# A change to a kernel

A Trainium2 kernel in Tile. Each change is traced through the code before it is run; then its result is given, and at the end why.

## The inputs

From the reference program:

~~~python
D_MODEL = 2048
BATCH = 1
SEQ = 256
DEPTH = 1
CHUNK = 64
HEAD_DIM = 64
D_SSD = D_MODEL
D_RWKV = D_MODEL
D_MIX = D_SSD + D_RWKV
SSD_HEADS = D_SSD // HEAD_DIM
SSD_GROUPS = 4
SSD_HPG = SSD_HEADS // SSD_GROUPS
SSD_STATE = 128
CONV_WIDTH = 4
D_XBC = D_SSD + 2 * SSD_GROUPS * SSD_STATE
RWKV_HEADS = D_RWKV // HEAD_DIM
DECAY_LORA = 96
AAA_LORA = 96
GATE_LORA = 256
D_RWKV_IN = 3 * D_RWKV + DECAY_LORA + AAA_LORA + GATE_LORA
D_IN = D_SSD + D_XBC + SSD_HEADS + D_RWKV_IN
D_FF = -(-8 * D_MODEL // (3 * 256)) * 256
RMS_EPS = 1e-6
GATED_NORM_EPS = 1e-5
GN_EPS = 64e-5
kernel_name = "hymba_style_ssd_rwkv7_hybrid_block"
_first_inputs = setup_inputs
_narrow_inputs = setup_inputs
~~~

The reference program's inputs, by name, type and shape:

~~~text
x: float32 [1, 256, 2048]
norm1_g: float32 [1, 2048]
w_in: float32 [1, 2048, 11744]
ssd_conv_w: float32 [1, 4, 3072]
ssd_conv_b: float32 [1, 3072]
ssd_dt_bias: float32 [1, 32]
ssd_A_log: float32 [1, 32]
ssd_D: float32 [1, 32]
ssd_norm_g: float32 [1, 2048]
rwkv_mu: float32 [1, 6592]
rwkv_w0: float32 [1, 2048]
rwkv_w2: float32 [1, 96, 2048]
rwkv_a0: float32 [1, 2048]
rwkv_a2: float32 [1, 96, 2048]
rwkv_g2: float32 [1, 256, 2048]
rwkv_k_k: float32 [1, 2048]
rwkv_k_a: float32 [1, 2048]
rwkv_r_k: float32 [1, 2048]
rwkv_gn_w: float32 [1, 2048]
rwkv_gn_b: float32 [1, 2048]
w_out: float32 [1, 4096, 2048]
norm2_g: float32 [1, 2048]
w_gate: float32 [1, 2048, 5632]
w_up: float32 [1, 2048, 5632]
w_down: float32 [1, 5632, 2048]
norm_f_g: float32 [2048]
~~~

## The kernel

This version passes the check below. Parts that the changes do not touch are left out, as marked.

~~~python
import heapq
from collections import deque
from contextlib import ExitStack
import concourse.bass as bass
import concourse.tile as tile
from concourse import mybir
from concourse.masks import make_identity
from concourse._compat import with_exitstack
F32 = mybir.dt.float32
F32R = mybir.dt.float32r
AF = mybir.ActivationFunctionType
ALU = mybir.AluOpType
AX = mybir.AxisListType
P = 128
T = 256
# ... lines 16 to 27 left out
class Side:
# ... lines 29 to 32 left out
    def at(self, tick, fn):
        heapq.heappush(self.q, (self.clock + tick, self.n, fn))
# ... lines 35 to 38 left out
    def tick(self):
        self.clock += 1
        while self.q and self.q[0][0] <= self.clock:
            heapq.heappop(self.q)[2]()
# ... lines 43 to 46 left out
def tile_hybrid_block(ctx: ExitStack, tc: tile.TileContext, x, norm1_g, w_in, conv_w, conv_b, dt_bias, A_log, D_skip,
                      ssd_norm_g, mu, w0, w2, a0, a2, g2, k_k, k_a, r_k, gn_w, gn_b, w_out, norm2_g, w_gate, w_up,
                      w_down, norm_f_g, out):
    nc = tc.nc
    PS = bass.MemoryType.PSUM
    x = x[0]
    out = out[0]
    w_in, conv_w, w2, a2, g2 = w_in[0], conv_w[0], w2[0], a2[0], g2[0]
    w_out, w_gate, w_up, w_down = w_out[0], w_gate[0], w_up[0], w_down[0]
    const = ctx.enter_context(tc.tile_pool(name="const", bufs=1))
    big = ctx.enter_context(tc.tile_pool(name="big", bufs=1))
    wpool = ctx.enter_context(tc.tile_pool(name="wpool", bufs=3))
    mm = ctx.enter_context(tc.tile_pool(name="mm", bufs=4, space=PS))
    mx = ctx.enter_context(tc.tile_pool(name="mx", bufs=4, space=PS))
    dram = ctx.enter_context(tc.tile_pool(name="dram", bufs=2, space=bass.MemoryType.DRAM))
    side = Side()
    def mmt(name):
        return mm.tile([P, 2, T], F32, name=name, tag="mm")
    def mxt(name):
        return mx.tile([P, 512], F32, name=name, tag="mx")
    def bc(ap, n):
        return ap.unsqueeze(ap.ndim).broadcast_to(list(ap.shape) + [n])
    h = big.tile([P, 2, D], F32, name="h")
    xv = x.rearrange("(b p) d -> p b d", p=P)
    ident = const.tile([P, P], F32, name="ident")
    make_identity(nc, ident)
    def constcol(val, name):
        t = const.tile([P, 1], F32, name=name)
        nc.vector.memset(t, val)
        return t
# ... lines 77 to 82 stand in the diff
    init = init_st.enter_context(tc.tile_pool(name="init", bufs=1))
    rown = init.tile([16, P], F32, name="rown")
    nc.sync.dma_start(out=rown, in_=norm1_g[0].rearrange("(r c) -> r c", c=P))
    for b in range(2):
        for n in range(2):
            nc.sync.dma_start(out=h[:, b, n * 1024:(n + 1) * 1024], in_=xv[:, b, n * 1024:(n + 1) * 1024])
    rows = [init.tile([P, P], F32, name=f"rows{i}") for i in range(3)]
    def load_rows(i, r0, vec, n):
        nc.gpsimd.dma_start(out=rows[i][r0:r0 + n], in_=vec.rearrange("(r c) -> r c", c=P))
    nc.vector.memset(rows[1], 0.0)
    nc.vector.memset(rows[2], 0.0)
    N2, NS, CB, GD, WD, AD = 0, 16, 32, 56, 58, 59
    load_rows(1, N2, norm2_g[0], 16)
    load_rows(1, NS, ssd_norm_g[0], 16)
    load_rows(1, CB, conv_b[0], 24)
    load_rows(1, GD, mu[0, 6336:6592], 2)
    nc.gpsimd.dma_start(out=rows[1][WD:WD + 1, 0:96], in_=mu[0:1, 6144:6240])
    nc.gpsimd.dma_start(out=rows[1][AD:AD + 1, 0:96], in_=mu[0:1, 6240:6336])
    MU, W0, A0, KK, KA, RK = 0, 48, 64, 80, 96, 112
    load_rows(0, MU, mu[0, 0:6144], 48)
    for r0, v in ((W0, w0), (A0, a0), (KK, k_k), (KA, k_a), (RK, r_k)):
        load_rows(0, r0, v[0], 16)
    for j in range(4):
        load_rows(2, 24 * j, conv_w[j], 24)
    colN = const.tile([P, 16], F32, name="colN")
    ps = mxt("ps_cols")
    nc.tensor.transpose(out=ps[:, :16], in_=rown, identity=ident[:16, :16])
# ... lines 110 to 116 stand in the diff
        nc.scalar.copy(hi, raw)
        nc.vector.tensor_tensor(lo, raw, hi.bitcast(F32), ALU.subtract)
        return hi, lo
    uh = ul = None
    ssq = [const.tile([P, 2, 4], F32, name=f"ssq{i}") for i in range(3)]
    rstd = [const.tile([P, 2], F32, name=f"rstd{i}") for i in range(3)]
    def square(i, pool, b, n, eng):
        src = h[:, b, n * 512:(n + 1) * 512]
        acc = ssq[i][:, b, n:n + 1]
        if eng == "act":
            nc.scalar.activation(pool.tile([P, 512], F32, name="sq_a"), src, AF.Square, accum_out=acc)
        else:
            nc.vector.scalar_tensor_tensor(pool.tile([P, 512], F32, name="sq_v"), src, 1.0, src, ALU.mult, ALU.mult,
                                           accum_out=acc)
    def finish(i, b):
        r = rstd[i][:, b:b + 1]
        nc.vector.tensor_reduce(r, ssq[i][:, b], axis=AX.X, op=ALU.add)
        nc.scalar.activation(r, r, AF.Sqrt, bias=eps6, scale=1.0 / D)
        nc.vector.reciprocal(r, r)
        return r
    def to_channels(i, gcol, pool):
        nonlocal uh, ul
        uh = big.tile([P, KT, T], F32R, name="uh")
        ul = big.tile([P, KT, T], F32R, name="ul")
        for n in range(4):
            xn = []
            for b in range(2):
                t = pool.tile([P, 512], F32, name="n_x", bufs=4)
                nc.vector.tensor_scalar(t, h[:, b, n * 512:(n + 1) * 512], rstd[i][:, b:b + 1], None, ALU.mult)
                xn.append(t)
            for k2 in range(2):
                ps = mxt("ps_n").rearrange("p (a t) -> p a t", a=2)
# ... lines 149 to 152 left out
                for j in range(2):
                    k = 4 * n + 2 * k2 + j
                    g = gcol[:, k:k + 1]
                    nc.scalar.activation(uh[:, k], ps[:, j], AF.Copy, scale=g)
                    nc.vector.scalar_tensor_tensor(ul[:, k], ps[:, j], g, uh[:, k].bitcast(F32), ALU.mult,
                                                   ALU.subtract)
    def load_a(w, cols, k0):
        raw = wpool.tile([P, 4, 256], F32, name="raw", tag="raw", bufs=4)
        wv = w.rearrange("(k p) c -> p k c", p=P)
        for at, n, c in cols:
            nc.sync.dma_start(out=raw[:, :, at:at + n], in_=wv[:, k0:k0 + 4, c:c + n])
        return raw
    def gemm_a(w, cols, name):
        ps = mmt(name)
        for k0 in range(0, KT, 4):
# ... lines 168 to 177 left out
            side.tick()
        return ps
    def gemm_b(w, r0, c0, acts, name):
        ps = [mmt(name).rearrange("p a t -> p (a t)") for _ in range(2)]
        n = len(acts)
        wv = w[r0:r0 + n * P, c0:c0 + 512].rearrange("(k p) c -> p k c", p=P)
        for k0 in range(0, n, 2):
            raw = wpool.tile([P, 2, 512], F32, name="raw", tag="raw", bufs=4)
            nc.sync.dma_start(out=raw, in_=wv[:, k0:k0 + 2])
            hi, lo = split(raw)
            for k in range(2):
                kt = k0 + k
                first, last = kt == 0, kt == n - 1
                ah, al = acts[kt]
                for b in range(2):
                    s = slice(b * P, (b + 1) * P)
                    nc.tensor.matmul(ps[b], ah[:, s], hi[:, k], start=first, stop=False)
                    nc.tensor.matmul(ps[b], ah[:, s], lo[:, k], start=False, stop=False)
                    nc.tensor.matmul(ps[b], al[:, s], hi[:, k], start=False, stop=last)
            side.tick()
        return ps
    def add_out(w, r0, ys, then=None):
        acts = [(yh[:, k], yl[:, k]) for yh, yl in ys for k in range(2)]
        for n in range(4):
            ps = gemm_b(w, r0, n * 512, acts, "ps_o")
            for b in range(2):
                d = h[:, b, n * 512:(n + 1) * 512]
                nc.vector.tensor_tensor(d, ps[b], d, ALU.add)
                if then is not None:
                    then(b, n)
    for b in range(2):
        for n in range(4):
            square(0, init, b, n, ("act", "vec")[n % 2])
        finish(0, b)
    to_channels(0, colN, init)
# ... lines 213 to 219 stand in the diff
    nc.gpsimd.affine_select(out=trimask, in_=trimask, compare_op=ALU.is_ge, fill=0.0, base=0, pattern=[[1, P]],
                            channel_multiplier=-1)
    mask2 = const.tile([P, 2, 64], F32, name="mask2")
    nc.gpsimd.memset(mask2, 1.0)
    for hh in range(2):
        for s in range(2):
            m = mask2[hh * 64:(hh + 1) * 64, s]
            nc.gpsimd.affine_select(out=m, in_=m, compare_op=ALU.is_gt if s == 0 else ALU.is_ge, fill=0.0,
                                    base=0, pattern=[[1, 64]], channel_multiplier=-1)
    sel = const.tile([P, 2, P], F32, name="sel")
    nc.vector.memset(sel, 0.0)
    for s in range(2):
        for hh in range(2):
            a = hh * 64
            nc.vector.tensor_tensor(sel[:, s, a + 32 * s:a + 32 * s + 32], ident[:, a:a + 32], ident[:, a + 32:a + 64],
                                    ALU.add)
    bmask = const.tile([P, 4], F32, name="bmask")
    nc.vector.tensor_reduce(bmask, ident[:, 0:64].rearrange("p (b t) -> p b t", t=16), axis=AX.X, op=ALU.add)
    bm2 = const.tile([P, 4], F32, name="bm2")
    nc.vector.tensor_reduce(bm2, ident[:, 64:128].rearrange("p (b t) -> p b t", t=16), axis=AX.X, op=ALU.add)
    nc.vector.tensor_tensor(bmask, bmask, bm2, ALU.add)
    pmask = const.tile([P, 2], F32, name="pmask")
    nc.vector.tensor_tensor(pmask, bmask[:, 0:2], bmask[:, 2:4], ALU.add)
    hmask = const.tile([P, 2], F32, name="hmask")
    nc.vector.tensor_tensor(hmask, bmask[:, 0:4:2], bmask[:, 1:4:2], ALU.add)
    msk16 = const.tile([P, 32], F32, name="msk16")
    nc.vector.memset(msk16, 0.0)
    nc.vector.tensor_copy(msk16[:, 0:16], pmask[:, 1:2].broadcast_to([P, 16]))
    smask = const.tile([P, 8, 64], mybir.dt.bfloat16, name="smask")
    nc.vector.memset(smask, 1.0)
    nc.vector.memset(smask[:, :, 0:1], 0.0)
    omA = const.tile([P, 48], F32, name="omA")
    nc.vector.tensor_scalar(omA, colA[:, MU:MU + 48], -1.0, 1.0, ALU.mult, ALU.add)
    omB = const.tile([P, 4], F32, name="omB")
    nc.vector.tensor_scalar(omB, colB[:, GD:GD + 4], -1.0, 1.0, ALU.mult, ALU.add)
    hwa = const.tile([P, 48], F32, name="hwa")
    nc.vector.tensor_scalar(hwa[:, 0:32], colA[:, W0:W0 + 32], 0.5, None, ALU.mult)
    nc.vector.tensor_scalar(hwa[:, 32:48], colA[:, KA:KA + 16], 0.5, None, ALU.mult)
    oka = const.tile([P, 16], F32, name="oka")
    nc.vector.tensor_scalar(oka, hwa[:, 32:48], -1.0, 1.0, ALU.mult, ALU.add)
    lora = ctx.enter_context(tc.tile_pool(name="lora", bufs=1))
    wd_t = lora.tile([96, T], F32, name="wd_t")
    ad_t = lora.tile([96, T], F32, name="ad_t")
    gd_t = lora.tile([P, 2, T], F32, name="gd_t")
    dt_c = lora.tile([P, T], F32, name="dt_c")
    def shift(dst, ps, om, m, n=P):
        nc.scalar.activation(dst, ps, AF.Copy, scale=om)
        nc.vector.scalar_tensor_tensor(dst[:, 1:], ps[:, :T - 1], m, dst[:, 1:], ALU.mult, ALU.add)
    ps = gemm_a(w_in, [(0, 96, CWD), (96, 32, CDT), (128, 128, CAD)], "ps_l0")
# ... lines 269 to 272 left out
    ps = gemm_a(w_in, [(0, 256, CGD)], "ps_l1")
    for j in range(2):
        shift(gd_t[:, j], ps[:, j], omB[:, j:j + 1], colB[:, GD + j:GD + j + 1])
    nc.scalar.activation(gd_t, gd_t, AF.Tanh, scale=0.5)
    nc.vector.tensor_scalar(gd_t, gd_t, 0.5, 0.5, ALU.mult, ALU.add)
    ssdc = ctx.enter_context(tc.tile_pool(name="ssdc", bufs=1))
# ... lines 279 to 283 left out
    cs_d = dram.tile([32, T], F32, name="cs_d", bufs=1)
    def dt_steps():
# ... lines 286 to 288 left out
        def s1():
            ps = mxt("ps_dt")
            for b in range(2):
                nc.tensor.transpose(out=ps[:, b * P:(b + 1) * P], in_=dt_c[:, b * P:(b + 1) * P], identity=ident)
            pv = ps[:, :T].rearrange("p (b c) -> p b c", b=2)[:, :, 96:128]
            nc.vector.tensor_tensor(v[0], pv, dtb[:, 0].unsqueeze(1).broadcast_to(mid), ALU.add)
            nc.scalar.activation(nA, dtb[:, 1], AF.Exp)
            nc.vector.scalar_tensor_tensor(v[1], v[0], -1.0, v[0], ALU.mult, ALU.max)
            nc.scalar.activation(v[1], v[1], AF.Exp, scale=-1.0)
            nc.vector.tensor_scalar(v[2], v[1], 2.0, None, ALU.add)
            nc.vector.reciprocal(v[2], v[2])
            nc.vector.tensor_tensor(v[1], v[1], v[2], ALU.mult)
            nc.vector.tensor_tensor(v[2], v[1], v[1], ALU.mult)
        def s2():
            nc.vector.tensor_scalar(v[3], v[2], 1.0 / 17, 1.0 / 15, ALU.mult, ALU.add)
            for c in (13, 11, 9, 7, 5, 3, 1):
                nc.vector.tensor_tensor(v[3], v[3], v[2], ALU.mult)
                nc.vector.tensor_scalar(v[3], v[3], 1.0 / c, None, ALU.add)
            nc.vector.scalar_tensor_tensor(v[3], v[3], 2.0, v[1], ALU.mult, ALU.mult)
            nc.vector.scalar_tensor_tensor(dt, v[0], 0.0, v[3], ALU.max, ALU.add)
            nc.vector.tensor_tensor(v[0], dt, nA.unsqueeze(1).broadcast_to(mid), ALU.mult)
            nc.vector.tensor_scalar(v[0], v[0], -1.0, None, ALU.mult)
        def s3():
            ps = mxt("ps_cs")
            ps2 = mxt("ps_cs2")
# ... lines 314 to 317 left out
            cst = pp.tile([32, T], F32, name="cst", tag="tmp", bufs=1)
            nc.vector.tensor_copy(cst, ps2[:32, :T])
            nc.sync.dma_start(out=cs_d, in_=cst)
        return [s1, s2, s3]
    side.spread(dt_steps(), 0, 4)
    ypool = ctx.enter_context(tc.tile_pool(name="ypool", bufs=2))
    est = ExitStack()
    rp = est.enter_context(tc.tile_pool(name="rp", bufs=1))
    pst = ExitStack()
    pp = pst.enter_context(tc.tile_pool(name="pp", bufs=1, side="right"))
    yq = deque()
    NCH = 8
    def rwkv_pair(pi, st):
        cb0 = 2 * pi
        def tl(name, shape=(P, 2, T), bufs=1, tag=None):
            return rp.tile(list(shape), F32, name=name, tag=tag or name, bufs=bufs)
        def pl(name, shape=(P, 2, T), bufs=1):
            return pp.tile(list(shape), F32, name=name, tag=name, bufs=bufs)
        def col(c, base, j):
            return c[:, base + cb0 + j:base + cb0 + j + 1]
        def ch(t):
            return t.rearrange("p b (c t) -> p (b c) t", c=4)
        def load():
            c0 = cb0 * P
            st["w2"] = pl("w2s", (96, 256))
            st["a2"] = pl("a2s", (96, 256))
            nc.sync.dma_start(out=st["w2"], in_=w2[:, c0:c0 + 256])
            nc.sync.dma_start(out=st["a2"], in_=a2[:, c0:c0 + 256])
        def load2():
            c0 = cb0 * P
            st["g2"] = tl("g2s", (P, 2, 256))
            nc.sync.dma_start(out=st["g2"], in_=g2[:, c0:c0 + 256].rearrange("(k p) c -> p k c", p=P))
            st["gnw"] = tl("gnw", (P, 2, 64))
            st["gnb"] = tl("gnb", (P, 2, 64))
            for t, src in ((st["gnw"], gn_w), (st["gnb"], gn_b)):
                s = src[0, c0:c0 + 256].rearrange("(b h v) -> h b v", h=2, v=64)
                for hh in range(2):
                    nc.sync.dma_start(out=t[hh * 64:(hh + 1) * 64], in_=s[hh].partition_broadcast(64))
        def decay():
            ps = mxt("ps_lw").rearrange("p (b t) -> p b t", b=2)
            th = pl("th")
            for j in range(2):
# ... lines 360 to 366 stand in the diff
            pr = pl("pr", (P, NCH, 65))
            nc.gpsimd.memset(pr[:, :, 0:1], 1.0)
            nc.scalar.activation(pr[:, :, 1:65], ch(cst), AF.Exp, scale=-DECAY)
            pin = pl("pin")
            nc.scalar.activation(pin, cst, AF.Exp, scale=DECAY)
            pt = tl("pt", (P, NCH), 3)
            nc.vector.tensor_copy(pt, pr[:, :, 64])
            st["pr"], st["pin"], st["pt"] = pr, pin, pt
        def rate():
            ps = mxt("ps_la").rearrange("p (b t) -> p b t", b=2)
            ta = pl("ta")
            for j in range(2):
                nc.tensor.matmul(ps[:, j], st["a2"][:, j * P:(j + 1) * P], ad_t, start=True, stop=True)
            for j in range(2):
                nc.scalar.activation(ta[:, j], ps[:, j], AF.Tanh, bias=col(hwa, 16, j), scale=0.5)
            st["ta"] = ta
        def keys():
            k, ta = st["k"], st["ta"]
# ... lines 385 to 392 stand in the diff
            q, kp, ta, pin = (st[n] for n in ("q", "kp", "ta", "pin"))
            nc.vector.scalar_tensor_tensor(ta, ta, 1.0, q, ALU.add, ALU.mult)
            bt = tl("bt")
            nc.vector.tensor_tensor(bt, ta, pin, ALU.mult)
            kt = tl("kt")
            nc.vector.tensor_tensor(kt, kp, pin, ALU.mult)
            st["bt"], st["kt"] = bt, kt
        def keysum():
            red = tl("red", (P, 2, NCH, 2), 2)
            sq = pl("tmp")
            nc.scalar.activation(sq, st["q"], AF.Square)
            headsum(red[:, 0], sq)
            st["red"] = red
        def headsum(dst, src):
            tr = pl("tmp2", (P, NCH, 64))
            nc.vector.transpose(tr.rearrange("p c t -> p (c t)"), src.rearrange("p b t -> p (b t)"))
            nc.vector.tensor_reduce(dst.rearrange("p c s -> p (c s)"),
                                    tr.rearrange("p c (s t) -> p (c s) t", t=32), axis=AX.X, op=ALU.add)
        def recept():
            ar = tl("ar", (P, NCH, 2, 64), 2)
            nc.vector.tensor_tensor(ar[:, :, 0], ch(st["q"]), st["pr"][:, :, 0:64], ALU.mult)
            nc.vector.tensor_tensor(ar[:, :, 1], ch(st["r"]), st["pr"][:, :, 1:65], ALU.mult)
            st["ar"] = ar
        def sums():
            red, r, kp = st["red"], st["r"], st["kp"]
            rk = pl("tmp")
            for j in range(2):
                nc.vector.scalar_tensor_tensor(rk[:, j], r[:, j], col(colA, RK, j), kp[:, j], ALU.mult, ALU.mult)
            headsum(red[:, 1], rk)
            ps = mxt("ps_sum")
# ... lines 423 to 425 left out
            nn = tl("nn", (P, NCH), 3)
            nc.vector.tensor_scalar(nn, po[:, 0], 1e-24, -2.0, ALU.max, ALU.mult)
            nc.vector.reciprocal(nn, nn)
            bon = tl("bon", (P, NCH), 3)
            nc.vector.tensor_copy(bon, po[:, 1])
            st["nn"], st["bon"] = nn, bon
        def hd(t, hh):
            return t[hh * 64:(hh + 1) * 64]
        def swap(dst, src, tmp):
# ... lines 435 to 439 left out
            for hh in range(2):
                for a in range(2):
                    p0, p1 = hh * 64 + 32 * a, hh * 64 + 32 * (1 - a)
                    nc.scalar.copy(dv[p0:p0 + 32, :, 1 - a], tv[p1:p1 + 32, :, a])
        def tok(name, key):
            def f():
                src = st[key]
                st[name] = tl(name, (P, NCH, 64), 2)
                swap(st[name], ch(src), pl("tmp2", (P, NCH, 64)))
            return f
        def amat(name, key, half):
            def f():
                if half == 0:
                    st[name] = tl(name, (P, NCH, 2, 64), 2)
                dst = st[name]
                src = ch(st[key])
                ps = mxt("ps_a").rearrange("p (c t) -> p c t", c=4)
                for c in range(4):
                    for hh in range(2):
                        nc.tensor.matmul(hd(ps, hh)[:, c], hd(src, hh)[:, half * 4 + c],
                                         hd(st["ar"], hh)[:, half * 4 + c].rearrange("p a t -> p (a t)"),
                                         start=True, stop=True)
                nc.vector.tensor_tensor(dst[:, half * 4:half * 4 + 4].rearrange("p c a t -> p c (a t)"), ps,
                                        mask2.rearrange("p a t -> p (a t)").unsqueeze(1).broadcast_to([P, 4, P]),
                                        ALU.mult)
                if name == "atb":
                    d = dst[:, half * 4:half * 4 + 4, 0]
                    nc.vector.tensor_tensor(d, d, bc(st["nn"][:, half * 4:half * 4 + 4], 64), ALU.mult)
            return f
        def inv_out():
            tm = tl("t1", (P, NCH, 4, 16), 2)
            nc.vector.tensor_tensor(tm, st["atb"][:, :, 0].rearrange("p c (b t) -> p c b t", t=16),
                                    bc(bmask, 16).unsqueeze(1).broadcast_to([P, NCH, 4, 16]), ALU.mult)
            dg = tl("dg", (P, NCH, 16))
            nc.vector.tensor_reduce(dg, tm.rearrange("p c b t -> p c t b"), axis=AX.X, op=ALU.add)
            sc = dram.tile([NCH, P, 16], F32, name="sc_n")
# ... lines 476 to 483 left out
        def inv_level(s):
            def f():
                nb, xb = st["nb"], st["xb"]
                nm = 8 // s
                def blocks(t, at, swap):
                    v = t[:, :nm * 34 * s].rearrange("p (m x) -> p m x", m=nm)[:, :, at:at + 16 * s]
# ... lines 490 to 499 left out
                if s == 2:
                    cut = [(slice(0, nm), r) for r in range(s)]
                    shp = [64, nm, s, s]
                    tv = tt[:, :nm * s * s].rearrange("p (r m c) -> p m r c", r=s, c=s)
                else:
                    cut = [(m, slice(0, s)) for m in range(nm)]
                    shp = [64, s, s, s]
                    tv = tt[:, :nm * s * s].rearrange("p (m r c) -> p m r c", r=s, c=s)
                tj = tv.rearrange("p m j c -> p m c j")
                def product(out, a, b):
                    for m, r in cut:
# ... lines 511 to 515 left out
                        nc.vector.tensor_reduce(out[:, m, r], pv, axis=AX.X, op=ALU.add)
# ... lines 517 to 519 left out
        def inv_in():
# ... lines 521 to 523 left out
            for key, src in (("XT", xbt), ("X", xv)):
                sc = dram.tile([NCH, P, 16], F32, name="sc_" + key)
                nc.sync.dma_start(out=sc.rearrange("c (x i) t -> (c x) i t", i=16), in_=src)
                cm = tl("cm", (P, NCH, 16), 2)
                nc.sync.dma_start(out=cm, in_=sc.rearrange("c p t -> p c t"))
                dst = tl(key, (P, NCH, 32))
                shp = [P, NCH, 2, 16]
                nc.vector.tensor_tensor(dst.rearrange("p c (b t) -> p c b t", t=16),
                                        cm.unsqueeze(2).broadcast_to(shp),
                                        bc(pmask, 16).unsqueeze(1).broadcast_to(shp), ALU.mult)
                st[key] = dst
        def blocks32(out, lhs, rhs, rows):
            for c in range(NCH):
# ... lines 537 to 540 left out
        def psb():
            return mxt("ps_b")[:, :NCH * 32].rearrange("p (c t) -> p c t", t=32)
        def lev16a():
            ps = psb()
            at = st["atb"][:, :, 0].rearrange("p c (m t) -> p c m t", m=2)
            for m in range(2):
                blocks32(ps, at[:, :, m], st["X"], [(h0 + 32 * m, h0 + 32 * m) for h0 in (0, 64)])
            t1 = tl("t1s", (P, NCH, 32))
            nc.vector.tensor_tensor(t1, ps, msk16.unsqueeze(1).broadcast_to([P, NCH, 32]), ALU.mult)
            st["t1"] = t1
        def lev16b():
            psx = psb()
            pst_ = psb()
            blocks32(pst_, st["t1"], st["XT"], D4)
            blocks32(psx, st["XT"], st["t1"], D2)
            for h0 in (0, 64):
                xx = st["X"][h0:h0 + 32]
                nc.vector.tensor_tensor(xx, psx[h0:h0 + 32], xx, ALU.add)
            nc.vector.tensor_tensor(st["XT"], pst_, st["XT"], ALU.add)
        def lev32a():
            ps = psb()
            blocks32(ps, st["atb"][:, :, 0, 32:64], st["X"], [(0, 32), (64, 96)])
            t1 = tl("t1s", (P, NCH, 32))
            for h0 in (32, 96):
                nc.scalar.copy(t1[h0:h0 + 32], ps[h0:h0 + 32])
            st["t1"] = t1
            xf = tl("XF", (P, NCH, 2, 32), 2)
            shp = [P, NCH, 2, 32]
            nc.vector.tensor_tensor(xf, st["XT"].unsqueeze(2).broadcast_to(shp),
                                    bc(hmask, 32).unsqueeze(1).broadcast_to(shp), ALU.mult)
            st["XF"] = xf
        def lev32b():
            ps = psb()
            blocks32(ps, st["t1"], st["XT"], [(32, 0), (96, 64)])
            for h0 in (0, 64):
                nc.scalar.copy(st["XF"][h0:h0 + 32, :, 1], ps[h0:h0 + 32])
# ... lines 577 to 657 stand in the diff
                nc.vector.tensor_tensor(yj, yj, st["gnb"][:, j].unsqueeze(1).broadcast_to([P, 4, 64]), ALU.add)
            vb = tl("ysq", (P, NCH, 64))
            nc.vector.tensor_tensor(vb, st["vt"], bc(st["bon"], 64), ALU.mult)
            nc.vector.tensor_tensor(Y, Y, vb, ALU.add)
        def final():
            yc = tl("yc", (P, NCH, 64), tag="ysq")
            swap(yc, st["Y"], tl("ysw", (P, NCH, 64), 2, tag="t1"))
            psg = mxt("ps_g").rearrange("p (b t) -> p b t", b=2)
            for j in range(2):
                for kk in range(2):
                    nc.tensor.matmul(psg[:, j], st["g2"][:, kk, j * P:(j + 1) * P], gd_t[:, kk], start=kk == 0,
                                     stop=kk == 1)
            yo = yc.rearrange("p (b c) t -> p b (c t)", b=2)
            nc.vector.tensor_tensor(yo, psg, yo, ALU.mult)
            yh = ypool.tile([P, 2, T], F32R, name="yh")
            yl = ypool.tile([P, 2, T], F32R, name="yl")
            yq.append((yh, yl))
            nc.scalar.copy(yh, yo)
            nc.vector.tensor_tensor(yl, yo, yh.bitcast(F32), ALU.subtract)
        amats = [recept, sums, amat("atb", "bt", 0), amat("atb", "bt", 1), inv_out, amat("atk", "kt", 0),
# ... lines 678 to 686 stand in the diff
    def window(pi, ticks):
        if pi < 8:
            w = pairs[pi]
            w["load"]()
            for t, n in ((0.2, "decay"), (1.2, "rate"), (4.2, "keys"), (5.2, "keys2"), (6.2, "keysum"), (7.2, "btt"),
                         (8.2, "vt"), (9.2, "ktt")):
                side.at(t, w[n])
        if 0 < pi < 9:
            w = pairs[pi - 1]
            side.spread(w["amats"], 0, 4)
            side.spread(w["inv"], 5, ticks - 1)
        if pi > 1:
            side.spread(pairs[pi - 2]["chain"], 0, ticks - 1)
    def out_rwkv(pi):
        if pi >= 0:
            add_out(w_out, 2048 + pi * 256, [yq.popleft()])
    for pi in range(8):
        st = {}
        pairs.append(rwkv_pair(pi, st))
        window(pi, 16 if pi > 2 else 12)
        for i, (n, c) in enumerate((("k", CK), ("v", CV), ("r", CR))):
            ps = gemm_a(w_in, [(0, 256, c + pi * 256)], "ps_rkv")
            t = pp.tile([P, 2, T], F32, name="rkv", tag="t" + n, bufs=1)
            for j in range(2):
                m = ((c - CR) // P) + 2 * pi + j
                shift(t[:, j], ps[:, j], omA[:, m:m + 1], colA[:, MU + m:MU + m + 1])
            st[n] = t
# ... lines 714 to 726 stand in the diff
        for s in range(1, 4):
# ... lines 728 to 733 stand in the diff
    nc.scalar.activation(BC, BC, AF.Silu)
    out_rwkv(5)
    side.drain()
    window(9, 18)
    def ssd_group(g, xc, zs):
        st = {}
        def tl(name, shape, bufs=1, tag=None):
            return sp.tile(list(shape), F32, name=name, tag=tag or name, bufs=bufs)
        hs = slice(8 * g, 8 * g + 8)
        def prep():
            csb = tl("csb", (P, 8, T), 2)
            nc.sync.dma_start(out=csb, in_=cs_d[hs].unsqueeze(0).broadcast_to([P, 8, T]))
            st["csb"] = csb
            xt = tl("xt", (P, 2, 8, 64))
            for c in range(2):
                ps = mxt("ps_xt")
                for j in range(4):
                    nc.tensor.transpose(out=ps[:, j * P:(j + 1) * P], in_=xc[j // 2][:, j % 2, c * P:(c + 1) * P],
                                        identity=ident)
                nc.scalar.copy(xt[:, c].rearrange("p a b -> p (a b)"), ps)
            st["xt"] = xt
        def cbt():
            ps = mxt("ps_cb").rearrange("p (a t) -> p a t", a=4)
            for c in range(2):
                s = slice(c * P, (c + 1) * P)
                nc.tensor.matmul(ps[:, c], BC[:, 0, g, s], BC[:, 1, g, s], start=True, stop=True)
            nc.tensor.transpose(out=ps[:, 2], in_=BC[:, 0, g, 0:P], identity=ident)
# ... lines 761 to 763 left out
            nc.scalar.copy(bt, ps[:, 2])
            st["cb"], st["btok"] = cb, bt
        def lmat(c):
            def f():
                L = tl("L", (P, 8, P), 2)
                for e in range(8):
                    nc.vector.tensor_scalar(L[:, e], st["csb"][:, e, c * P:(c + 1) * P],
                                            cs[:, c, 8 * g + e:8 * g + e + 1], 0.0, ALU.subtract, ALU.min)
# ... lines 772 to 774 left out
                nc.vector.tensor_tensor(xd, st["xt"][:, c], bc(dt[:, c, hs], 64), ALU.mult)
                st["xd"] = xd
            return f
        def diag(c):
            def f():
                L = st["L"]
                nc.vector.tensor_tensor(L, L, st["cb"][:, c].unsqueeze(1).broadcast_to([P, 8, P]), ALU.mult)
                ps = mxt("ps_yd").rearrange("p (e v) -> p e v", e=8)
# ... lines 783 to 785 left out
                nc.vector.tensor_tensor(y, st["xt"][:, c], bc(dtb[:, 2, hs], 64), ALU.mult)
                nc.vector.tensor_tensor(y, ps, y, ALU.add)
                st["y"] = y
            return f
        def state():
            dec = tl("dec", (P, 8))
            nc.vector.tensor_tensor(dec, st["csb"][:, :, P - 1], cs[:, 0, hs], ALU.subtract)
            nc.scalar.activation(dec, dec, AF.Exp)
            xs = tl("xs", (P, 8, 64))
            nc.vector.tensor_tensor(xs, st["xd"], bc(dec, 64), ALU.mult)
            ps = mxt("ps_st")
            nc.tensor.matmul(ps, st["btok"], xs.rearrange("p e v -> p (e v)"), start=True, stop=True)
            sv = tl("sv", (P, 512))
            nc.scalar.copy(sv, ps)
            st["sv"] = sv
        def off():
            ec = tl("ec", (P, 8))
            nc.scalar.activation(ec, cs[:, 1, hs], AF.Exp)
            ps = mxt("ps_of").rearrange("p (e v) -> p e v", e=8)
            nc.tensor.matmul(ps, BC[:, 1, g, P:T], st["sv"], start=True, stop=True)
            t = tl("xs", (P, 8, 64))
            nc.vector.tensor_tensor(t, ps, bc(ec, 64), ALU.mult)
            nc.vector.tensor_tensor(st["y"], st["y"], t, ALU.add)
        def post(c):
            def f():
                y = st["y"].rearrange("p e v -> p (e v)")
                nc.vector.tensor_tensor(y, y, zs[:, c], ALU.mult)
                sq = tl("xs", (P, 8, 64))
                ss = tl("ss", (P, 1), 2)
                nc.scalar.activation(sq.rearrange("p e v -> p (e v)"), y, AF.Square, accum_out=ss)
                nc.scalar.activation(ss, ss, AF.Sqrt, bias=eps5, scale=1.0 / 512)
                nc.vector.reciprocal(ss, ss)
                nc.vector.tensor_scalar(y, y, ss, None, ALU.mult)
                ps = mxt("ps_yc").rearrange("p (a t) -> p a t", a=4)
                for j in range(4):
                    nc.tensor.transpose(out=ps[:, j], in_=y[:, j * P:(j + 1) * P], identity=ident)
                if c == 0:
                    st["yq"] = [tuple(ypool.tile([P, 2, T], F32R, name=n) for n in ("yh", "yl")) for _ in range(2)]
                    yq.extend(st["yq"])
                for j in range(4):
                    yh, yl = (t[:, j % 2, c * P:(c + 1) * P] for t in st["yq"][j // 2])
                    gg = colB[:, NS + 4 * g + j:NS + 4 * g + j + 1]
                    nc.scalar.activation(yh, ps[:, j], AF.Copy, scale=gg)
                    nc.vector.scalar_tensor_tensor(yl, ps[:, j], gg, yh.bitcast(F32), ALU.mult, ALU.subtract)
# ... lines 830 to 832 left out
    for g in range(4):
        xc = []
        for i in range(2):
            ps = gemm_a(w_in, [(0, 256, CXBC + g * 512 + i * 256)], "ps_xs")
            t = xz.tile([P, 2, T], F32, name="xc", tag=f"xc{i}")
# ... lines 838 to 843 left out
        else:
            add_out(w_out, (g - 2) * 512, [yq.popleft() for _ in range(2)])
        psz = gemm_b(w_in, 0, g * 512, uacts, "ps_z")
        zs = xz.tile([P, 2, 512], F32, name="zs")
        for b in range(2):
            nc.scalar.activation(zs[:, b], psz[b], AF.Silu)
        side.drain()
        if g == 0:
            est.close()
            est = ExitStack()
            sp = est.enter_context(tc.tile_pool(name="sp", bufs=1))
        side.spread(ssd_group(g, xc, zs), 0, 18 if g < 3 else 6)
    add_out(w_out, 2 * 512, [yq.popleft() for _ in range(2)])
    side.drain()
    npool = tc.alloc_tile_pool(name="npool", bufs=2, side="right")
    add_out(w_out, 3 * 512, [yq.popleft() for _ in range(2)], lambda b, n: square(1, npool, b, n, ("act", "vec")[b]))
    est.close()
# ... lines 861 to 864 left out
    xzst.close()
    fp = ctx.enter_context(tc.tile_pool(name="fp", bufs=2))
    gfb = fp.tile([P, D], F32, name="gfb", bufs=1)
    nc.gpsimd.dma_start(out=gfb, in_=norm_f_g.partition_broadcast(P))
    prev = None
    for j in range(D_FF // 512):
        acts = []
        for i in range(2):
            c = j * 512 + i * 256
            ah = fp.tile([P, 2, T], F32R, name="ah", bufs=5)
            al = fp.tile([P, 2, T], F32R, name="al", bufs=5)
            acts.append((ah, al))
            psg = gemm_a(w_gate, [(0, 256, c)], "ps_gt")
            sg = fp.tile([P, 2, T], F32, name="sg")
# ... lines 879 to 881 left out
            nc.scalar.copy(ah, sg)
            nc.vector.tensor_tensor(al, sg, ah.bitcast(F32), ALU.subtract)
# ... lines 884 to 888 left out
    ws = []
    for n in range(4):
        raw = wpool.tile([P, 2, 512], F32, name="raw", tag="raw", bufs=4)
        nc.sync.dma_start(out=raw, in_=w_down[r0:r0 + 256, n * 512:(n + 1) * 512].rearrange("(k p) c -> p k c", p=P))
        hi = fp.tile([P, 2, 512], F32R, name="dhi", bufs=4)
        lo = fp.tile([P, 2, 512], F32R, name="dlo", bufs=4)
        nc.scalar.copy(hi, raw)
        nc.vector.tensor_tensor(lo, raw, hi.bitcast(F32), ALU.subtract)
        ws.append((hi, lo))
    ov = out.rearrange("(b p) d -> p b d", p=P)
    for b in range(2):
        s = slice(b * P, (b + 1) * P)
        hg = []
        for n, (hi, lo) in enumerate(ws):
# ... lines 903 to 908 left out
            nc.vector.tensor_tensor(h[:, b, c], ps, h[:, b, c], ALU.add)
            square(2, fp, b, n, "act")
            if b == 0 and n == 0:
                nc.scalar.activation(warm, ssq[2][:, 0, 0:1], AF.Sqrt)
            t = fp.tile([P, 512], F32, name="hg", bufs=8)
# ... lines 914 to 916 left out
        for n in range(4):
            c = slice(n * 512, (n + 1) * 512)
            t = hg[n]
            if n % 2:
                nc.scalar.activation(t, t, AF.Copy, scale=r)
# ... lines 922 to 928 left out
def kernel(**inputs):
# ... lines 930 to 936 left out
    for name in _INS:
        a = _np.ascontiguousarray(inputs[name])
        arrays[f"in_{name}_dram"] = a
        args.append(nc.dram_tensor(f"in_{name}_dram", a.shape, _mybir.dt.from_np(a.dtype), kind="ExternalInput").ap())
    for i, (shape, dtype) in enumerate(_OUTS):
        dt = _mybir.dt.from_np(_np.dtype(dtype))
        args.append(nc.dram_tensor(f"out_{i}_dram", shape, dt, kind="ExternalOutput").ap())
# ... lines 944 to 947 left out
~~~

## The check

Each version is built for the chip and then run in the instruction-level simulator with its race detector on. The run must end, and the outputs must be finite and agree with the reference within bounds. A version can fail by a data race, a semaphore race, a deadlock, NaN or inf, wrong values, a read of memory that it has not written, or a refusal by the build. The simulator fills memory that was never written with NaN and refuses most reads of bytes that still belong to an earlier tile. Tile gives a tile its slot at its first write; tiles of one tag take their slots in the order in which the code first writes them, while other ready work may be reordered; a deadlock over slots is found when the kernel is built. The race detector takes semaphore waits and drains, with what follows from them, as order. Queue order serves between TensorE's matmuls and transposes, except in the row-tile case below; on another engine it does not order a compute instruction's write after an earlier compute instruction's read, whatever the distance. It also counts as data races, when nothing orders them, two engines on one PSUM bank and 32-partition quadrant, reads included; two matmuls from different row tiles of one tiling mode into one bank and quadrant; and two Pool instructions in which different Q7 cores both read or both write the same 16 partitions, the cores being counted from each operand's start partition. A wait on an engine's compute instruction covers its earlier compute instructions. Most reads of SBUF or PSUM bytes last written under another tensor's name are refused, padding included.

## Change 1, to the kernel above

~~~diff
--- before.py
+++ after.py
@@ -77,6 +77,7 @@
     eps6 = constcol(1e-6, "eps6")
     eps5 = constcol(1e-5, "eps5")
     epsg = constcol(64e-5, "epsg")
+    half = constcol(0.5, "half")
     warm = const.tile([P, 1], F32, name="warm")
     nc.scalar.activation(warm, eps6, AF.Sqrt)
     init_st = ExitStack()
@@ -110,7 +111,7 @@
     nc.vector.tensor_copy(colN, ps[:, :16])
     colA = const.tile([P, P], F32, name="colA")
     colB = const.tile([P, P], F32, name="colB")
-    colC = const.tile([P, P], F32, name="colC")
+    colC = const.tile([P, 96], F32, name="colC")
     def split(raw):
         hi = wpool.tile(list(raw.shape), F32R, name="whi", tag="whi", bufs=4)
         lo = wpool.tile(list(raw.shape), F32R, name="wlo", tag="wlo", bufs=4)
@@ -213,7 +214,7 @@
     for r, c in ((rows[1], colB), (rows[0], colA), (rows[2], colC)):
         ps = mxt("ps_cols")
         nc.tensor.transpose(out=ps[:, :P], in_=r, identity=ident)
-        nc.vector.tensor_copy(c, ps[:, :P])
+        nc.vector.tensor_copy(c, ps[:, :c.shape[1]])
     init_st.close()
     trimask = const.tile([P, P], F32, name="trimask")
     nc.gpsimd.memset(trimask, 1.0)
@@ -360,7 +361,7 @@
                 nc.tensor.matmul(ps[:, j], st["w2"][:, j * P:(j + 1) * P], wd_t, start=True, stop=True)
             for j in range(2):
                 nc.scalar.activation(th[:, j], ps[:, j], AF.Tanh, bias=col(hwa, 0, j), scale=0.5)
-            nc.vector.tensor_scalar(th, th, 0.5, 0.5, ALU.mult, ALU.add)
+            nc.scalar.activation(th, th, AF.Identity, bias=half, scale=0.5)
             cst = th
             nc.vector.tensor_tensor_scan(cst.rearrange("p b t -> p (b t)"), smask.rearrange("p a b -> p (a b)"),
                                          th.rearrange("p b t -> p (b t)"), 0.0, ALU.mult, ALU.add)
@@ -385,8 +386,8 @@
             q = pl("q")
             kp = pl("kp")
             for j in range(2):
-                nc.vector.tensor_scalar(q[:, j], k[:, j], col(colA, KK, j), None, ALU.mult)
-                nc.vector.tensor_scalar(kp[:, j], ta[:, j], col(hwa, 32, j), col(oka, 0, j), ALU.mult, ALU.add)
+                nc.scalar.activation(q[:, j], k[:, j], AF.Copy, scale=col(colA, KK, j))
+                nc.scalar.activation(kp[:, j], ta[:, j], AF.Identity, bias=col(oka, 0, j), scale=col(hwa, 32, j))
             nc.vector.tensor_tensor(kp, kp, k, ALU.mult)
             st["q"], st["kp"] = q, kp
         def keys2():
@@ -577,81 +578,74 @@
             st["XF"] = st["XF"].rearrange("p c s t -> p c (s t)")
         def step_r(c):
             def f():
-                ps = mxt("ps_r").rearrange("p (b t) -> p b t", b=8)
+                ry = [mxt("ps_r").rearrange("p (b t) -> p b t", b=8) for _ in range(2)]
                 for j in range(2):
                     cc = 4 * j + c
                     for hh in range(2):
-                        nc.tensor.matmul(hd(ps, hh)[:, j], hd(st["atk"], hh)[:, cc, 0], hd(st["vt"], hh)[:, cc],
-                                         start=True, stop=c == 0)
+                        nc.tensor.matmul(ry[hh][:, j], hd(st["atk"], hh)[:, cc].rearrange("p a t -> p (a t)"),
+                                         hd(st["vt"], hh)[:, cc], start=True, stop=c == 0)
                     if c:
                         for hh in range(2):
-                            nc.tensor.matmul(hd(ps, hh)[:, j], hd(st["ar"], hh)[:, cc, 0], hd(st["S"], hh)[:, j],
-                                             start=False, stop=True)
+                            nc.tensor.matmul(ry[hh][:, j], hd(st["ar"], hh)[:, cc].rearrange("p a t -> p (a t)"),
+                                             hd(st["S"], hh)[:, j], start=False, stop=True)
+                if c == 0:
+                    st["Y"] = tl("Y", (P, NCH, 64))
+                    st["ws"] = tl("ws", (P, NCH, 64))
                 rs = tl("rs", (P, 2, 64), 2)
-                nc.scalar.copy(rs, ps[:, 0:2])
+                for hh in range(2):
+                    nc.scalar.copy(hd(rs, hh), ry[hh][0:64, 0:2])
+                for hh in range(2):
+                    nc.scalar.copy(hd(st["Y"], hh)[:, c::4], ry[hh][64:P, 0:2])
                 ps = mxt("ps_w").rearrange("p (b t) -> p b t", b=8)
                 for j in range(2):
                     for hh in range(2):
                         nc.tensor.matmul(hd(ps, hh)[:, j], hd(st["XF"], hh)[:, 4 * j + c], hd(rs, hh)[:, j],
                                          start=True, stop=True)
-                ws = tl("ws", (P, 2, 64), 2)
-                nc.vector.tensor_tensor(ws, ps[:, 0:2], bc(st["nn"][:, c::4], 64), ALU.mult)
-                st["ws"] = ws
+                nc.vector.tensor_tensor(st["ws"][:, c::4], ps[:, 0:2], bc(st["nn"][:, c::4], 64), ALU.mult)
             return f
         def step_s(c):
             def f():
-                ws = st["ws"]
-                if c < 3:
-                    ps = mxt("ps_s").rearrange("p (b t) -> p b t", b=8)
-                    for j in range(2):
-                        cc = 4 * j + c
-                        for hh in range(2):
-                            nc.tensor.matmul(hd(ps, hh)[:, j], hd(st["ktt"], hh)[:, cc], hd(st["vt"], hh)[:, cc],
-                                             start=True, stop=False)
-                        for hh in range(2):
-                            nc.tensor.matmul(hd(ps, hh)[:, j], hd(st["btt"], hh)[:, cc], hd(ws, hh)[:, j],
-                                             start=False, stop=True)
-                    sn = tl("sn", (P, 2, 64), 2)
-                    pt = st["pt"][:, c::4]
-                    if c:
-                        nc.vector.tensor_tensor(sn, ps[:, 0:2], st["S"], ALU.add)
-                        nc.vector.tensor_tensor(sn, sn, bc(pt, 64), ALU.mult)
-                    else:
-                        nc.vector.tensor_tensor(sn, ps[:, 0:2], bc(pt, 64), ALU.mult)
-                ps = mxt("ps_y").rearrange("p (b t) -> p b t", b=8)
+                ps = mxt("ps_s").rearrange("p (b t) -> p b t", b=8)
                 for j in range(2):
                     cc = 4 * j + c
                     for hh in range(2):
-                        nc.tensor.matmul(hd(ps, hh)[:, j], hd(st["atk"], hh)[:, cc, 1], hd(st["vt"], hh)[:, cc],
+                        nc.tensor.matmul(hd(ps, hh)[:, j], hd(st["ktt"], hh)[:, cc], hd(st["vt"], hh)[:, cc],
                                          start=True, stop=False)
                     for hh in range(2):
-                        nc.tensor.matmul(hd(ps, hh)[:, j], hd(st["atb"], hh)[:, cc, 1], hd(ws, hh)[:, j],
-                                         start=False, stop=c == 0)
-                    if c:
-                        for hh in range(2):
-                            nc.tensor.matmul(hd(ps, hh)[:, j], hd(st["ar"], hh)[:, cc, 1], hd(st["S"], hh)[:, j],
-                                             start=False, stop=True)
-                if c == 0:
-                    st["Y"] = tl("Y", (P, NCH, 64))
-                nc.scalar.copy(st["Y"][:, c::4], ps[:, 0:2])
-                if c < 3:
-                    st["S"] = sn
+                        nc.tensor.matmul(hd(ps, hh)[:, j], hd(st["btt"], hh)[:, cc], hd(st["ws"], hh)[:, cc],
+                                         start=False, stop=True)
+                sn = tl("sn", (P, 2, 64), 2)
+                pt = st["pt"][:, c::4]
+                if c:
+                    nc.vector.tensor_tensor(sn, ps[:, 0:2], st["S"], ALU.add)
+                    nc.vector.tensor_tensor(sn, sn, bc(pt, 64), ALU.mult)
+                else:
+                    nc.vector.tensor_tensor(sn, ps[:, 0:2], bc(pt, 64), ALU.mult)
+                st["S"] = sn
             return f
+        def outputs():
+            ps = mxt("ps_y").rearrange("p (b t) -> p b t", b=8)
+            for cc in range(NCH):
+                for hh in range(2):
+                    nc.tensor.matmul(hd(ps, hh)[:, cc], hd(st["atb"], hh)[:, cc, 1], hd(st["ws"], hh)[:, cc],
+                                     start=True, stop=True)
+            nc.vector.tensor_tensor(st["Y"], ps, st["Y"], ALU.add)
         def gnorm():
             Y = st["Y"]
             mv = tl("mv", (P, 2, NCH), 2)
-            nc.vector.tensor_reduce(mv[:, 0], Y, axis=AX.X, op=ALU.add)
-            nc.vector.tensor_scalar(mv[:, 0], mv[:, 0], 1.0 / 64, None, ALU.mult)
-            nc.vector.tensor_tensor(Y, Y, bc(mv[:, 0], 64), ALU.subtract)
+            nm, rs = mv[:, 0], mv[:, 1]
+            nc.vector.tensor_reduce(nm, Y, axis=AX.X, op=ALU.add)
+            nc.vector.tensor_scalar(nm, nm, -1.0 / 64, None, ALU.mult)
             sq = tl("ysq", (P, NCH, 64))
-            nc.scalar.activation(sq, Y, AF.Square)
-            nc.vector.tensor_reduce(mv[:, 1], sq, axis=AX.X, op=ALU.add)
-            nc.scalar.activation(mv[:, 1], mv[:, 1], AF.Sqrt, bias=epsg, scale=1.0 / 64)
-            nc.vector.reciprocal(mv[:, 1], mv[:, 1])
-            st["mv"] = mv
+            for c in range(NCH):
+                nc.scalar.activation(sq[:, c], Y[:, c], AF.Square, bias=nm[:, c:c + 1], accum_out=rs[:, c:c + 1])
+            nc.scalar.activation(rs, rs, AF.Sqrt, bias=epsg, scale=1.0 / 64)
+            nc.vector.reciprocal(rs, rs)
+            nc.vector.tensor_tensor(nm, nm, rs, ALU.mult)
+            for c in range(NCH):
+                nc.scalar.activation(Y[:, c], Y[:, c], AF.Identity, bias=nm[:, c:c + 1], scale=rs[:, c:c + 1])
         def gnorm2():
-            Y, mv = st["Y"], st["mv"]
-            nc.vector.tensor_tensor(Y, Y, bc(mv[:, 1], 64), ALU.mult)
+            Y = st["Y"]
             for j in range(2):
                 yj = Y[:, 4 * j:4 * j + 4]
                 nc.vector.tensor_tensor(yj, yj, st["gnw"][:, j].unsqueeze(1).broadcast_to([P, 4, 64]), ALU.mult)
@@ -678,9 +672,9 @@
                  amat("atk", "kt", 1)]
         inv = [inv_level(1), inv_level(2), inv_level(4), inv_level(8), inv_in, lev16a, lev16b, lev32a, lev32b]
         chain = [load2]
-        for c in range(4):
+        for c in range(3):
             chain += [step_r(c), step_s(c)]
-        chain += [gnorm, gnorm2, final]
+        chain += [step_r(3), outputs, gnorm, gnorm2, final]
         return dict(load=load, decay=decay, rate=rate, keys=keys, keys2=keys2, keysum=keysum, vt=tok("vt", "v"),
                     btt=tok("btt", "bt"), ktt=tok("ktt", "kt"), amats=amats, inv=inv, chain=chain)
     pairs = []
@@ -714,13 +708,7 @@
         out_rwkv(pi - 3)
         side.drain()
     window(8, 20)
-    side.tick()
-    side.tick()
-    pst.close()
     xzst = ExitStack()
-    bcp = xzst.enter_context(tc.tile_pool(name="bcp", bufs=1, side="right"))
-    xz = xzst.enter_context(tc.tile_pool(name="xz", bufs=2, side="right"))
-    BC = bcp.tile([P, 2, 4, T], F32, name="BC")
     def conv(dst, ps, blk):
         w = [colC[:, 24 * j + blk:24 * j + blk + 1] for j in range(4)]
         nc.scalar.activation(dst, ps, AF.Identity, bias=colB[:, CB + blk:CB + blk + 1], scale=w[3])
@@ -728,6 +716,11 @@
             nc.vector.scalar_tensor_tensor(dst[:, s:], ps[:, :T - s], w[3 - s], dst[:, s:], ALU.mult, ALU.add)
     for i in range(4):
         ps = gemm_a(w_in, [(0, 256, CXBC + 2048 + i * 256)], "ps_bc")
+        if i == 0:
+            pst.close()
+            bcp = xzst.enter_context(tc.tile_pool(name="bcp", bufs=1, side="right"))
+            xz = xzst.enter_context(tc.tile_pool(name="xz", bufs=2, side="right"))
+            BC = bcp.tile([P, 2, 4, T], F32, name="BC")
         for j in range(2):
             b = 2 * i + j
             conv(BC[:, b // 4, b % 4], ps[:, j], 16 + b)
~~~

### Trace

1. The hunks in order.
 - A `half` column, [P,1], goes into `const`.
 - `colC` narrows from 128 to 96 columns.
 - Its evacuation copy takes `c.shape[1]` columns.
 - The affine in `decay` moves from VectorE to ScalarE.
 - `q` and `kp` in `keys` move to ScalarE.
 - `step_r` takes two `mx` banks `ry` and produces rows for both the solve and `Y`. `ws` becomes [P,8,64] with one buffer.
 - `step_s` keeps only the state update. A new `outputs` adds the `atb`·`ws` part of `Y`.
 - `gnorm` normalizes with per-chunk activations, and `gnorm2` loses its multiply.
 - The chain list is re-cut.
 - Two `side.tick()` calls go. `pst.close()` and the right-side pools move after the first BC gemm.

2. `colC`: the reads are `colC[:, 24 * j + blk...]`. With j=3 and blk=23 the index is 95, the last of 96. `load_rows(2, 24 * j, ..., 24)` fills rows 0–95 of `rows[2]`. The transpose still writes 128 PSUM columns, and the copy takes 96 for `colC` and 128 for `colA` and `colB`. Every column used is written.

3. `half`: `constcol` memsets it before any side step runs. The `half` in `amat(name, key, half)` is that function's own parameter, and `decay` has no such local. `AF.Identity` with a column bias already occurs in `conv`. The value 0.5·th+0.5 is unchanged, in place with equal patterns. The preceding tanh writes are on ScalarE too; the Trainium skill warns for VectorE that a same-engine read after write needs a semaphore, and Tile tracks the RAW on `th` and emits the wait.

4. `keys`: q = k·KK by `Copy` with a column scale, as in `shift`. `kp` = ta·hwa[32+..] + oka, bias `oka` and scale `hwa`, matching the old multiply-then-add. `hwa` and `oka` are written before any pair. `keys2` later overwrites `ta` on VectorE, a cross-engine WAR that Tile sees.

5. `step_r` shapes, c=0, j=0, hh=0: lhsT is `atk[0:64, 0]` of [64,2,64] flattened to [64,128], rhs is `vt[0:64, 0]` of [64,64], and the output `ry[0][:, 0]` is [128,64]. Rows 0–63 hold atk₀ᵀv and rows 64–127 atk₁ᵀv. For c=2, j=1, cc=6: `ar[:, 6]` has the same layout and adds arᵀS. The old `ps_y` used `st["S"]` before the assignment `st["S"] = sn`; the new `step_r(c)` reads the S left by `step_s(c-1)`, the same state.

6. Do the two row tiles meet in one bank? hh=0 reads partitions 0–63 and writes only `ry[0]`; hh=1 reads 64–127 and writes only `ry[1]`. The list makes two tiles, and live tiles never share a bank. Reusing one M=128 bank for both hh would have clashed; `ry[hh]` closes that.

7. Accumulation bits. In bank `ry[0]` the order for c>0 is: j=0 start, j=0 add, j=1 start, j=1 add. The Trainium skill's PSUM page says a `first_mm` clears the bits of the whole bank in the quadrants written. The j=1 start clears j=0's bits only after j=0's last add, and data stays. In `outputs` each of the 16 matmuls is alone in its group, so clearing harms nothing; hh=0 writes quadrants 0–1 and hh=1 quadrants 2–3, so its row tiles do not share a bank quadrant.

8. Evacuation: `hd(rs, hh)` from `ry[hh][0:64, 0:2]`, [64,2,64] both sides. For hh=1 it moves partitions 0–63 to 64–127; `Y` for hh=0 moves 64–127 to 0–63. ScalarE already shifts partitions in `swap`'s `nc.scalar.copy(dv[p0:p0 + 32...], tv[p1:p1 + 32...])`, starts here are 0 and 64, and ScalarE may read PSUM. Both operands start and end inside 128 partitions.

9. `mx` has four slots. `step_r` holds ry0, ry1, then `ps_w`: three. First writes come in that order, and `ry` is released by copies that need their own matmuls and slots of `rs` and `Y`. `rs` precedes `ps_w`. No later `mx` tile is needed to free an earlier one.

10. `Y` and `ws`: allocated at c=0. `c::4` writes chunks c and c+4, so c=0..3 covers all eight. `step_s(c)` reads `ws[:, cc]` for chunks already written. `outputs` follows `step_r(3)`. With one buffer, the next pair's `ws` comes in the next window after `side.drain()`, when the previous `outputs` is already emitted. `Y` + `ps` has one PSUM input, legal on VectorE.

11. Does a slot cycle arise through `vt` (two buffers)? Pair pi writes its `vt` near tick 9 while pair pi-2 reads its own until `gnorm2`, so the new `vt` must wait for later-emitted chain work. That work uses `mx`, `rs`, `ws`, `sn`, `Y`, `mv` and `ysq`. Of these only `mx` is shared with other pairs' work in that window, and no `mx` tile emitted there waits on the new `vt`: its consumers are in the next windows. Other ready work may be reordered, so the chain proceeds. `atb`'s new last reader, `outputs`, meets only pair pi-1's second slot. No cycle.

12. `gnorm`: nm = −ΣY/64. Square(Y+nm) accumulates into `rs[:, c]`, c=0..7. Sqrt(rs/64+eps), then reciprocal, gives rstd; nm·rstd is the bias and rstd the scale: (Y−mean)·rstd. The dropped multiply in `gnorm2` is thus already done. `sq` is only a sink. Could the in-place `Y` write race the earlier Square reads on ScalarE, where queue order does not help? VectorE's reciprocal waits on the Sqrt, which covers the Squares, and the Identity waits on VectorE's `nm` product. That chain orders both `Y` and the overwrite of `nm`.

13. The chain: 1+6+1+4=12 entries, as before. The final `step_s(3)` dropped has no state update to do (old `if c < 3`).

14. Pool close: gemm i=0 has 16/4=4 ticks, where the old code had two before `pst.close()`. The `pp` users in window 8 are `recept` and `sums`, the first two of seven items spread over 0–4. The spread body is left out, but the old code already had the `pp` users finished by two ticks, and now four pass. `BC` is assigned before the first `conv(BC...)`, and `xzst` exists before it is entered. No right-side pool opens between. Ticks then total 16+4=20 with `out_rwkv(5)`, and a `drain` follows.

15. Space: `ws` grows from 2×512 to 2048 bytes, +1024; `colC` gives back 128 and `half` takes one small pad. The visible pools are large (48 KiB in `big`, 48 KiB in `wpool`, about 64 KiB in `rp`), and the inverse levels' and `ssdc` tiles are left out, so the total cannot be formed. Moving the close does not raise a peak: `pp` and `bcp`/`xz` still do not coexist.

16. Weighing: the arithmetic matches term by term. The riskiest new access is the pair of M=128 matmuls from two row tiles, closed by `ry[hh]`. The remaining exposure is about 1 KiB of SBUF in an unseen total. The forecast is a pass.

Verdict before the run: it passes the check (chance of passing: 80 in 100).

### Result

The version passed the check.

## Why change 1 passed

A near version failed with a data race:

~~~text
PsumBankConflict: PSUM bank conflict (core 0): PE WRITE(ps_r_1875) and the earlier PE WRITE(ps_r_1875) both use PSUM bank 6, partitions 0-31, and nothing orders them: the earlier instruction is PE instruction #1024 and engine PE is only synchronized with PE instructions through #990. PSUM collision: two Tensor Engine matmuls from different row tiles (stationary operands at SBUF partitions 0 and 64, tiling mode 64x128) write the same PSUM bank quadrant (partitions 0-127 and 0-127) without ordering. The PE array runs different row tiles of one tiling mode concurrently; on trn2 this is NRT error 1004 (PSUM_COLLISION) at 4 or more fp32 columns per matmul and silently wrong sums at 1-2 columns.
[cut]
~~~

From that version to this one (the hunks that bear on the fault; 3 others are left out):

~~~diff
--- before.py
+++ after.py
@@ -579,19 +579,22 @@
         def step_r(c):
             def f():
-                ps = mxt("ps_r").rearrange("p (b t) -> p b t", b=8)
+                ry = [mxt("ps_r").rearrange("p (b t) -> p b t", b=8) for _ in range(2)]
                 for j in range(2):
                     cc = 4 * j + c
                     for hh in range(2):
-                        nc.tensor.matmul(ps[:, 2 * j + hh], hd(st["atk"], hh)[:, cc].rearrange("p a t -> p (a t)"),
+                        nc.tensor.matmul(ry[hh][:, j], hd(st["atk"], hh)[:, cc].rearrange("p a t -> p (a t)"),
                                          hd(st["vt"], hh)[:, cc], start=True, stop=c == 0)
                     if c:
                         for hh in range(2):
-                            nc.tensor.matmul(ps[:, 2 * j + hh],
-                                             hd(st["ar"], hh)[:, cc].rearrange("p a t -> p (a t)"),
+                            nc.tensor.matmul(ry[hh][:, j], hd(st["ar"], hh)[:, cc].rearrange("p a t -> p (a t)"),
                                              hd(st["S"], hh)[:, j], start=False, stop=True)
-                st["ry"] = ps
+                if c == 0:
+                    st["Y"] = tl("Y", (P, NCH, 64))
+                    st["ws"] = tl("ws", (P, NCH, 64))
                 rs = tl("rs", (P, 2, 64), 2)
                 for hh in range(2):
-                    nc.scalar.copy(hd(rs, hh), ps[0:64, hh:4:2])
+                    nc.scalar.copy(hd(rs, hh), ry[hh][0:64, 0:2])
+                for hh in range(2):
+                    nc.scalar.copy(hd(st["Y"], hh)[:, c::4], ry[hh][64:P, 0:2])
                 ps = mxt("ps_w").rearrange("p (b t) -> p b t", b=8)
                 for j in range(2):
@@ -599,40 +602,33 @@
                         nc.tensor.matmul(hd(ps, hh)[:, j], hd(st["XF"], hh)[:, 4 * j + c], hd(rs, hh)[:, j],
                                          start=True, stop=True)
-                ws = tl("ws", (P, 2, 64), 2)
-                nc.vector.tensor_tensor(ws, ps[:, 0:2], bc(st["nn"][:, c::4], 64), ALU.mult)
-                st["ws"] = ws
+                nc.vector.tensor_tensor(st["ws"][:, c::4], ps[:, 0:2], bc(st["nn"][:, c::4], 64), ALU.mult)
             return f
         def step_s(c):
             def f():
-                ws = st["ws"]
-                if c < 3:
-                    ps = mxt("ps_s").rearrange("p (b t) -> p b t", b=8)
-                    for j in range(2):
-                        cc = 4 * j + c
-                        for hh in range(2):
-                            nc.tensor.matmul(hd(ps, hh)[:, j], hd(st["ktt"], hh)[:, cc], hd(st["vt"], hh)[:, cc],
-                                             start=True, stop=False)
-                        for hh in range(2):
-                            nc.tensor.matmul(hd(ps, hh)[:, j], hd(st["btt"], hh)[:, cc], hd(ws, hh)[:, j],
-                                             start=False, stop=True)
-                    sn = tl("sn", (P, 2, 64), 2)
-                    pt = st["pt"][:, c::4]
-                    if c:
-                        nc.vector.tensor_tensor(sn, ps[:, 0:2], st["S"], ALU.add)
-                        nc.vector.tensor_tensor(sn, sn, bc(pt, 64), ALU.mult)
-                    else:
-                        nc.vector.tensor_tensor(sn, ps[:, 0:2], bc(pt, 64), ALU.mult)
-                ps = st["ry"]
+                ps = mxt("ps_s").rearrange("p (b t) -> p b t", b=8)
                 for j in range(2):
+                    cc = 4 * j + c
                     for hh in range(2):
-                        nc.tensor.matmul(ps[64:P, 2 * j + hh], hd(st["atb"], hh)[:, 4 * j + c, 1], hd(ws, hh)[:, j],
+                        nc.tensor.matmul(hd(ps, hh)[:, j], hd(st["ktt"], hh)[:, cc], hd(st["vt"], hh)[:, cc],
+                                         start=True, stop=False)
+                    for hh in range(2):
+                        nc.tensor.matmul(hd(ps, hh)[:, j], hd(st["btt"], hh)[:, cc], hd(st["ws"], hh)[:, cc],
                                          start=False, stop=True)
-                if c == 0:
-                    st["Y"] = tl("Y", (P, NCH, 64))
+                sn = tl("sn", (P, 2, 64), 2)
+                pt = st["pt"][:, c::4]
+                if c:
+                    nc.vector.tensor_tensor(sn, ps[:, 0:2], st["S"], ALU.add)
+                    nc.vector.tensor_tensor(sn, sn, bc(pt, 64), ALU.mult)
+                else:
+                    nc.vector.tensor_tensor(sn, ps[:, 0:2], bc(pt, 64), ALU.mult)
+                st["S"] = sn
+            return f
+        def outputs():
+            ps = mxt("ps_y").rearrange("p (b t) -> p b t", b=8)
+            for cc in range(NCH):
                 for hh in range(2):
-                    nc.scalar.copy(hd(st["Y"], hh)[:, c::4], ps[64:P, hh:4:2])
-                if c < 3:
-                    st["S"] = sn
-            return f
+                    nc.tensor.matmul(hd(ps, hh)[:, cc], hd(st["atb"], hh)[:, cc, 1], hd(st["ws"], hh)[:, cc],
+                                     start=True, stop=True)
+            nc.vector.tensor_tensor(st["Y"], ps, st["Y"], ALU.add)
         def gnorm():
             Y = st["Y"]
~~~

The easiest place to break is `step_r`. Fusing both halves of `atk` (and of `ar`) makes each output 128 partitions tall, while the operands of hh=0 and hh=1 start at partitions 0 and 64, so they are two row tiles writing all four quadrants. `ry = [mxt("ps_r")... for _ in range(2)]` gives each row tile its own bank, and every write goes to `ry[hh][:, j]`.

The near version held one `ps` and wrote `ps[:, 2 * j + hh]` from both row tiles. Its message names that: two writes of `ps_r`, bank 6, stationary operands at 0 and 64, mode 64x128, partitions 0-127 twice. Disjoint columns do not help. The rule is in the message and in the Trainium skill's PSUM page: different row tiles of one tiling mode may not write one bank and quadrant unordered, and queue order is not enough.

That version also wrote `ps[64:P, 2 * j + hh]` from both halves in `step_s`, the same hazard, which the printed part of the message does not name. Here `outputs` writes `hd(ps, hh)[:, cc]`, so hh=0 and hh=1 keep to different quadrants, and the sum with `Y` is done on VectorE. The old kernel was protected likewise by `hd(ps, hh)[:, j]`.

On a chip. No chip run of this version is shown, and a pass in the simulator leaves that open.

The trace in hindsight. Step 6 decided it: it asked whether the two row tiles meet in one bank, closed on `ry[hh]`, and said that one shared bank "would have clashed", which the near run shows. Step 7 closed the same question for `outputs` by quadrants. Step 14 rested in part on the unprinted body of the spread helper, and step 15 left the SBUF total open. The pass settles both as far as the build and the simulator go, along with the slot order of steps 9 and 11.

To carry over. When matmuls whose operands start at partitions 0 and 64 are fused so that each output spans 128 partitions, check that each row tile has its own PSUM bank. Disjoint columns of one bank do not keep them apart.
